# A change to a kernel

A Trainium2 kernel in raw Bass. Each change is traced through the code before it is run; then its result is given, and at the end why.

## The inputs

From the reference program:

~~~python
D_MODEL = 1024
BATCH = 1
SEQ = 512
DEPTH = 1
D_MIX = D_MODEL
HEAD_DIM = 64
ATTN_HEADS = (D_MIX // 2) // HEAD_DIM
ATTN_DIM = ATTN_HEADS * HEAD_DIM
CONV_DIM = D_MIX - ATTN_DIM
CONV_K = 3
IDX_HEADS = 8
IDX_DIM = 64
IDX_SCALE = (IDX_DIM ** -0.5) * (IDX_HEADS ** -0.5)
TOPK_KEYS_MAX = 256
QUERY_BLOCK = 128
ROPE_THETA = 500000.0
ROPE_DIM = HEAD_DIM // 4
N_EXPERTS = 64
TOP_K_EXPERTS = 8
EXPERT_DIM = 256
SHARED_DIM = 256
ROUTED_SCALE = 2.5
DISPATCH_BLOCK = 128
EPS = 1e-6
IN_SPLITS = (CONV_DIM, CONV_DIM, CONV_DIM, ATTN_DIM, ATTN_DIM, ATTN_DIM,
             IDX_HEADS * IDX_DIM, IDX_DIM, IDX_HEADS)
IN_COLS = sum(IN_SPLITS)
DEPTH_2 = 2
CHUNK = 64
Q_BLOCK = 128
N_MIXERS = 2
N_A = (DEPTH_2 + 1) // 2
N_B = DEPTH_2 // 2
MLA_HEADS = 8
MLA_NOPE = 128
MLA_ROPE = 64
MLA_V = 128
MLA_Q_RANK = 384
MLA_KV_RANK = 256
MLA_IN = MLA_Q_RANK + MLA_KV_RANK + MLA_ROPE
ROPE_THETA_2 = 10000.0
DIFF_HEADS = 8
DIFF_HEAD_DIM = 64
DIFF_V = 2 * DIFF_HEAD_DIM
def setup_inputs(seed=0):
    out = dict(first_inputs(seed))
    for name, value in second_inputs(seed + 1).items():
        if name != "x":
            out[name + "_2"] = value
    return out
def setup_inputs(seed=0):
    import zlib
    import numpy as np
    out = dict(_drawn_inputs(seed))
    spreads = {}
    factors = {'q_norm_g': 8.0,
     'k_norm_g': 8.0,
     'kidx_norm_g': 5.12,
     'mla_g_q_2': 8.0,
     'mla_g_kv_2': 8.0,
     'diff_lam_k1_2': 2.908,
     'diff_lam_q2_2': 56.472,
     'diff_lam_k2_2': 200.0,
     'diff_g_sub_2': 70.75}
    for name, (base, spread) in spreads.items():
        noise = np.random.default_rng([zlib.crc32(name.encode()), seed]).standard_normal(out[name].shape)
        drawn = base * np.exp(spread * noise) if base else spread * noise
        out[name] = __import__('jax').numpy.asarray(drawn.astype(out[name].dtype))
    for name, factor in factors.items():
        out[name] = (out[name] * factor).astype(out[name].dtype)
    return out
~~~

## The kernel

This version passes the check below. Parts that the changes do not touch are left out, as marked.

~~~python
from contextlib import ExitStack
import numpy as np
import concourse.bass as bass
from concourse import mybir
ALU = mybir.AluOpType
ACT = mybir.ActivationFunctionType
AX_X = mybir.AxisListType.X
F32 = mybir.dt.float32
F32R = mybir.dt.float32r
I32 = mybir.dt.int32
P = 128
D = 1024
# ... lines 13 to 76 left out
GROUP = 4
ADA_CHUNKS = 48
def build(nc, wstream, wada, cvec, consts, cols, rbias, positions, wexp, wrouter, lists, xT, out, first=True, second=True):
    with ExitStack() as ctx:
# ... lines 81 to 111 left out
        def place(name, shape, at, dt=F32):
# ... lines 113 to 142 left out
        def expert_pair(j, ci):
            return (eraw[:, ER_PLACE[j]:ER_PLACE[j] + 2, :].rearrange("p c n -> p (c n)"),
                    wstream[bass.ds(ci, 2)].rearrange("c p n -> (c p n)").rearrange("(p n) -> p n", p=P))
# ... lines 146 to 211 left out
        def _(pool):
            pool.sem_inc(chunk_used, RING)
            pool.sem_inc(sem("more_used"), ER)
            pool.sem_inc(sem("more_xt"), 1)
            pool.sem_inc(sem("more_y"), 1)
            pool.sem_inc(sem("more_sent"), 2)
            pool.sem_inc(bank_free[0], 1)
            pool.sem_inc(bank_free[1], 1)
# ... lines 220 to 240 left out
        passed_act, passed_pool = sem("passed_act"), sem("passed_pool")
# ... lines 242 to 249 left out
        def linear(name, pattern, loops, units, rhs, evac_act, evac_dve, act_incs=None, before=(), extra_dve=None,
# ... lines 251 to 274 left out
            def looped(eng, body):
                if loops == 1:
                    body(0)
                elif four:
# ... lines 279 to 400 left out
        def layer_norm(per, eps, gain, bias, high=None, low=None, whole_before=None):
            (part, part0), (shift, shift0) = tally("norm_partial", 5), tally("norm_shift", 2)
            (cen, cen0), (a, a0), (added, ad0) = tally("norm_centred", 15), tally("norm_squares", DT + 2), tally("norm_added", 5)
            (b, b0), (used, used0), (var, var0) = tally("norm_sums", 1), tally("norm_squares_used", 1), tally("norm_spread", 1)
# ... lines 405 to 412 left out
            def square(act, m):
# ... lines 414 to 419 left out
                elif m >= 2:
# ... lines 421 to 499 left out
            def finish(whole_now=True, whole_pool=False, fourth=None):
                @stage("pe")
                def _(pe):
# ... lines 503 to 507 left out
                    nc.tensor.matmul(PS[:, SQUARES, :], const("ones"), rstd[:], start=False, stop=True).then_inc(used, 1)
# ... lines 509 to 536 left out
                def _(dve):
# ... lines 538 to 544 left out
                    dve.wait_ge(used, used0 + 1)
# ... lines 546 to 567 left out
        def attention(name, heads, maps, dv, score, values, oh, ol, mask, scale, E_, Pt, S2,
# ... lines 569 to 587 left out
            def _(pe):
# ... lines 589 to 623 left out
                for s in range(n + 3):
# ... lines 625 to 628 left out
                    elif s < n and s % 2 == 0:
# ... lines 630 to 763 left out
        def residual(units, scale=None, gate=None):
            def a(act, u, i, b, g):
                pass
            def d(dve, u, i, b, g):
                unit_wait(dve, g, i, units)
                x = X[:, i * units + u, :]
                if gate is not None:
                    nc.vector.scalar_tensor_tensor(out=x, in0=PS[:, b, :], scalar=gate(u), in1=x,
# ... lines 772 to 776 left out
        def gated(name, loops, sg, a_, ah, al, pairs, units, gate=None, down=None, g0=None, between=None):
# ... lines 778 to 786 left out
            def a(act, u, i, b, g):
# ... lines 788 to 791 left out
                if v % 2 == 0:
# ... lines 793 to 797 left out
                    act.sem_inc(bank_free[b], 1)
                else:
                    act.wait_ge(s_f, i * (reps * pairs) + (n + 1 + f0))
                    act.sem_inc(passed_act, 1)
                    nc.scalar.activation(ah(n, i), a_[:, n % 2, :], ACT.Copy).then_inc(s_h, 1)
            def d(dve, u, i, b, g):
# ... lines 804 to 811 left out
                if gate is not None:
                    gate(dve, r, v // 2, i, a_[:, n % 2, :], s_f)
                else:
                    dve.sem_inc(s_f, 1)
# ... lines 816 to 821 left out
        if first:
# ... lines 823 to 1284 left out
            def wout_ready(pe, k):
                if k < 4:
                    pe.wait_ge(conv_low, k + 1)
                elif k == 4:
# ... lines 1289 to 1314 left out
            linear("wout1", tiles_of(8, 8, 8), 1, 8,
                   lambda k: (CVh[:, k, :], CVl[:, k, :]) if k < 4 else (Oh[:, k - 4, :], Ol[:, k - 4, :]),
                   *residual(8, gate=lambda u: cond[:, 16 + u:17 + u]), k_ready=wout_ready,
# ... lines 1318 to 1325 left out
            IDX = place("IDX", [P, 256], 10496, I32)
            IDXC = place("IDXC", [P, 8], 11008, I32)
            YIXC = place("YIXC", [P, 4], 11016, I32)
# ... lines 1329 to 1476 left out
            def list_places(dve, r):
# ... lines 1478 to 1485 left out
                nc.vector.tensor_scalar(IDX[:].rearrange("p (e r) -> p r e", r=4)[:, r, :], LU[:], -12582912.0, None,
# ... lines 1487 to 1533 left out
            def _(pool):
                pool.wait_ge(sem("gates"), 2)
                pool.sem_inc(passed_pool, 1)
# ... lines 1537 to 1541 left out
                pool.sem_inc(sem("gate_sums"), 1)
                pool.wait_ge(sem("gates"), 3)
                pool.sem_inc(passed_pool, 1)
# ... lines 1545 to 1741 left out
                    pe.wait_ge(ht_split, i * 4 + n + 1)
                    if n:
                        pe.wait_ge(y_ready, i * 4 + n)
                pe.wait_ge(split_done, i * 24 + ci + 1)
                r = slice(c * P, c * P + P)
                for half in range(2):
                    w = slice(half * 512, half * 512 + 512)
                    mm = three_pass(PS[:, 6 + half, :], HHh[:, s, r], HHl[:, s, r], wh[:, ci % RING, w], wl[:, ci % RING, w],
                                    c == 0, c == 1)
                mm.then_inc(chunk_used, 1)
            def act_xt(act, n, i):
                s = n % 2
                act.wait_ge(xt_ps, i * 4 + n + 1)
                if n >= 2:
                    act.wait_ge(chunk_used, i * 24 + up_end(n - 2))
                nc.scalar.activation(XTh[:, s, :], PS[:, 2:4, :].rearrange("p a b -> p (a b)"), ACT.Copy).then_inc(xt_high, 1)
            def dve_xt(dve, n, i):
                s = n % 2
                dve.wait_ge(xt_high, i * 4 + n + 1)
                nc.vector.tensor_tensor(XTl[:, s, :], PS[:, 2:4, :].rearrange("p a b -> p (a b)"),
                                        XTh[:, s, :].bitcast(F32), ALU.subtract).then_inc(xt_split, 1)
            def act_silu(act, n, i):
                s = n % 2
                act.wait_ge(chunk_used, i * 24 + up_end(n))
                nc.scalar.activation(SG[:, s, :], PS[:, s, 0:256], ACT.Silu).then_inc(silu_done, 1)
            def dve_hid(dve, n, i):
                s = n % 2
                dve.wait_ge(gate_at, n + 1)
                dve.wait_ge(silu_done, i * 4 + n + 1)
                nc.vector.scalar_tensor_tensor(out=HG[:, s, :], in0=SG[:, s, :], scalar=GS[:, n % 4:n % 4 + 1],
                                               in1=PS[:, s, 256:512], op0=ALU.mult, op1=ALU.mult).then_inc(hid_full, 1)
            def act_ht(act, n, i):
                s = n % 2
                act.wait_ge(ht_ps, i * 4 + n + 1)
                nc.scalar.activation(HHh[:, s, :], PS[:, 4, 0:256], ACT.Copy).then_inc(ht_high, 1)
            def dve_ht(dve, n, i):
                s = n % 2
                dve.wait_ge(ht_high, i * 4 + n + 1)
                nc.vector.tensor_tensor(HHl[:, s, :], PS[:, 4, 0:256], HHh[:, s, :].bitcast(F32),
                                        ALU.subtract).then_inc(ht_split, 1)
            def act_y(act, n, i):
                s = n % 2
                act.wait_ge(chunk_used, i * 24 + down_end(n))
                if n >= 2:
                    act.wait_ge(y_out[s], i * 32 + 16 * (n // 2))
                nc.scalar.activation(YS[:, s, :], PS[:, 6:8, :].rearrange("p a b -> p (a b)"), ACT.Copy).then_inc(y_ready, 1)
            def gate_column(pool, n):
                s = n % 4
                pool.wait_ge(xg_in[s], 16 * (n // 4 + 1))
                pool.sem_inc(passed_pool, 1)
                if n >= 4:
                    pool.wait_ge(hid_full, n - 3)
                    pool.sem_inc(passed_pool, 1)
                pool.tensor_copy(GS[:, s:s + 1], XG[:, s, D + n:D + n + 1]).then_inc(gate_at, 1)
            def gather(pool, n, i):
                s = n % 4
                if n >= 4:
                    pool.wait_ge(xg_in[s], i * 16 + 16 * (n // 4))
                    pool.sem_inc(passed_pool, 1)
                if n >= 4:
                    pool.wait_ge(xt_ps, i * 4 + n - 3)
                    pool.sem_inc(passed_pool, 1)
                if n >= 4:
                    pool.wait_ge(gate_at, n - 3)
                    pool.sem_inc(passed_pool, 1)
                pool.indirect_dma_start(out=XG[:, s, :], out_offset=None, in_=h2rows,
                                        in_offset=bass.IndirectOffsetOnAxis(ap=IDX[:, 4 * n:4 * n + 1], axis=0),
                                        bounds_check=S - 1, oob_is_err=False).then_inc(xg_in[s], 16)
            def scatter(pool, n, i):
                s = n % 2
                if n >= 2:
                    pool.wait_ge(y_out[s], 16 * (n // 2))
                    pool.sem_inc(passed_pool, 1)
                elif n == 0:
                    pool.wait_ge(sem("sum_zero"), 32 * NB)
                    pool.sem_inc(passed_pool, 1)
                pool.wait_ge(y_ready, i * 4 + n + 1)
                pool.sem_inc(passed_pool, 1)
                pool.indirect_dma_start(out=ysum[s], out_offset=bass.IndirectOffsetOnAxis(ap=IDX[:, 4 * n:4 * n + 1], axis=0),
                                        in_=YS[:, s, :], in_offset=None, bounds_check=S - 1, oob_is_err=False,
# ... lines 1822 to 1828 stand in the diff
            def more_gather(pool, p, code, i=0):
                b = 4 + p % 2
# ... lines 1831 to 1842 stand in the diff
                                        bounds_check=S - 1, oob_is_err=False).then_inc(ov["rows"], 16)
            def more_xt(pe, p, i=0):
                pe.wait_ge(ov["rows"], i * (16 * GROUP) + 16 * (p + 1))
                if isinstance(i, int) and p == 0:
                    pe.wait_ge(xt_split, E)
                for m in range(DT):
                    mm = nc.tensor.transpose(PS[:, 2 + m // 4, (m % 4) * P:(m % 4) * P + P],
                                             XG[:, p % 2, m * P:(m + 1) * P], const("ident"))
                mm.then_inc(ov["xt"], 1)
            def more_xh(act, p, i=0):
                act.wait_ge(ov["xt"], i * GROUP + (p + 2))
                if isinstance(i, int) and p == 0:
                    act.wait_ge(chunk_used, up_end(E - 2))
                nc.scalar.activation(XTh[:, 0, :], PS[:, 2:4, :].rearrange("p a b -> p (a b)"), ACT.Copy).then_inc(ov["xc"], 1)
            def more_xl(dve, p, i=0):
                dve.wait_ge(ov["xc"], i * GROUP + (p + 1))
                nc.vector.tensor_tensor(XTl[:, 0, :], PS[:, 2:4, :].rearrange("p a b -> p (a b)"),
                                        XTh[:, 0, :].bitcast(F32), ALU.subtract).then_inc(ov["xl"], 1)
            def more_high(act, p, c, i=0):
                g = 6 * p + c
                act.wait_ge(expert_arrived[g % ER // 2], i * (96 * GROUP // ER) + (96 * E // ER + 16 * (g // ER + 1)))
                act.wait_ge(ov["used"], i * (6 * GROUP) + (g + ER - RING + 1))
                act.wait_ge(chunk_used, EXPERT1 + RING if g > 2 else EXPERT1 + g + 1)
                nc.scalar.activation(wh[:, g % RING, :], eraw[:, ER_PLACE[g % ER], :], ACT.Copy).then_inc(ov["high"], 1)
            def more_low(dve, p, c, i=0):
                g = 6 * p + c
                dve.wait_ge(ov["high"], i * (6 * GROUP) + (g + 1))
                nc.vector.tensor_tensor(wl[:, g % RING, :], eraw[:, ER_PLACE[g % ER], :],
                                        wh[:, g % RING, :].bitcast(F32), ALU.subtract).then_inc(ov["split"], 1)
            LIST_ROUND = {4 + 3 * x: 2 * ROUNDS + x for x in range(2 * ROUNDS)}
            LIST_APART = {n + 1: q // ROUNDS for n, q in LIST_ROUND.items() if q % ROUNDS == ROUNDS - 1}
            LIST_TURN = {1: 1, **{n + 2: r for n, r in LIST_APART.items()}}
            def steps(eng, first_, step):
                first_()
                for n in range(E - 4):
                    step(n, 0)
                eng.wait_ge(sem("blocks_dma"), 32)
                more[eng.engine] = more_count(eng)
                for n in range(E - 4, E):
                    step(n, 0)
            @stage("pe")
            def _(pe):
                def prologue():
                    pe.wait_ge(bank_free[0], unit_x // 2 + 1)
                    for c in range(4):
                        if c == 2:
                            pe_xt(pe, 1, 0)
                            pe.wait_ge(bank_free[1], unit_x // 2 + 1)
                        pe_up(pe, 0, 0, c)
                def step(n, i):
                    if n + 1 < E:
                        pe_up(pe, n + 1, i, 0)
                    pe_ht(pe, n, i)
                    if n + 1 < E:
                        pe_up(pe, n + 1, i, 1)
                    if n + 2 < E:
                        pe_xt(pe, n + 2, i)
                    elif n + 2 == E:
                        more_xt(pe, 0)
                    if n in LIST_TURN:
                        list_turn(pe, LIST_TURN[n])
                    if n == 1:
                        more_sum(pe)
                    if n + 1 < E:
                        pe_up(pe, n + 1, i, 2)
                        pe_up(pe, n + 1, i, 3)
                    pe_down(pe, n, i, 0)
                    pe_down(pe, n, i, 1)
                steps(pe, prologue, step)
            @stage("act")
            def _(act):
                def split(ci, at):
                    if ci < EXPERT1:
                        split_act(act, ci, at)
                def prologue():
                    act_xt(act, 0, 0)
                    for c in range(4):
                        split(cb + c + AHEAD, 0)
                        if c == 2:
                            act_xt(act, 1, 0)
# ... lines 1923 to 1994 left out
            @stage("pool")
            def _(pool):
                def prologue():
                    pool.wait_ge(sem("places"), 1)
                    pool.wait_ge(h2_low, hl0 + DT)
                    pool.wait_ge(sem("h2_out"), 48)
                    for n in range(4):
                        gather(pool, n, 0)
                    gate_column(pool, 0)
                    more_counts(pool)
                def step(n, i):
                    if n == 4:
                        pool.wait_ge(sem("blocks"), 1)
                        pool.dma_start(blocks, TBI[:]).then_inc(sem("blocks_dma"), 16)
                    if n == 6:
                        pool.wait_ge(sem("blocks_dma"), 16)
                        pool.dma_start(TB[0:1, :], blocks[0:68, :].rearrange("(o p) c -> o (p c)", o=1)).then_inc(sem("blocks_dma"), 16)
                    if n + 1 < E:
                        gate_column(pool, n + 1)
                    if n + 4 < E:
                        gather(pool, n + 4, i)
                    elif n + 2 < E:
                        if n + 4 == E:
                            pool.wait_ge(sem("places"), 4)
                        p = n + 4 - E
                        more_gather(pool, p, pool.value_load(TB[0:1, 3 * p + 1:3 * p + 2], min_val=0, max_val=255))
                    scatter(pool, n, i)
                steps(pool, prologue, step)
            def more_blocks(eng, block_, group_end):
                count = more[eng.engine]
                with ExitStack() as nest:
                    for p in range(GROUP):
                        nest.enter_context(eng.If(count > p))
                        block_(p, 0)
                    nest.enter_context(eng.If(count > GROUP))
                    with eng.Fori(1, (MORE + GROUP) // GROUP) as i:
                        with eng.If(count > i * GROUP):
                            block_(0, i)
                            for p in range(1, GROUP):
                                with eng.If(count > i * GROUP + p):
                                    block_(p, i)
                            group_end()
            @stage("sp")
            def _(sp):
                sp.wait_ge(sem("blocks_dma"), 32)
                more[sp.engine] = more_count(sp)
                def block_(p, i):
                    e = sp.value_load(TB[0:1, bass.ds(i * (3 * GROUP) + 3 * p, 1)] if not isinstance(i, int)
                                      else TB[0:1, 3 * p:3 * p + 1], min_val=0, max_val=E - 1)
                    sp.wait_ge(split_done, EXPERT1 - (p + 1) % 2 * 6)
                    for c in range(0, 6, 2):
                        g = 6 * p + c
                        at = ER_PLACE[g % ER]
                        sp.wait_ge(ov["used"], i * (6 * GROUP) + (g + 2))
                        sp.dma_start(eraw[:, at:at + 2, :], wexp[e, c:c + 2].rearrange("c p n -> p c n")
                                     ).then_inc(expert_arrived[g % ER // 2], 16)
                more_blocks(sp, block_, lambda: sp.sem_inc(passed_sp, 1))
                sp.wait_ge(sem("rows_whole"), 1)
                sp.wait_ge(sem("ya_free"), 1)
                for q in range(4):
                    for s in range(2):
                        sp.dma_start(YF[:, s, q, :, :], ysum[s].rearrange("(b p) (q d) -> q p b d", p=P, q=4)[q]
                                     ).then_inc(ya_in[q], 16)
                with sp.Fori(EXPERT0 // RING + 1, CHUNKS // RING - 6 * E // RING) as i:
                    for c in range(RING):
                        sp.wait_ge(split_done, i * RING + (6 * E + c + 1 - RING))
                        sp.dma_start(raw[:, c, :], wstream[i * RING + (6 * E + c)]).then_inc(raw_arrived[c], 16)
            @stage("pool")
            def _(pool):
                def code_of(p, i):
                    at = 3 * p + 1
                    return pool.value_load(TB[0:1, bass.ds(i * (3 * GROUP) + at, 1)] if not isinstance(i, int)
                                           else TB[0:1, at:at + 1], min_val=0, max_val=255)
                def expert_of(p, i):
                    at = 3 * p
                    return pool.value_load(TB[0:1, bass.ds(i * (3 * GROUP) + at, 1)] if not isinstance(i, int)
                                           else TB[0:1, at:at + 1], min_val=0, max_val=E - 1)
                def more_gate(p, i):
                    b = p % 2
                    if not isinstance(i, int) or p >= 2:
# ... lines 2075 to 2088 stand in the diff
                                            in_=YS[:, p % 2, :], in_offset=None, bounds_check=S - 1, oob_is_err=False,
                                            compute_op=ALU.add).then_inc(ov["out"], 16)
                    with pool.If(more[pool.engine] > i * GROUP + (p + 1)):
                        pool.wait_ge(ov["rows"], i * (16 * GROUP) + 16 * (p + 3))
                        pool.sem_inc(passed_pool, 1)
                    pool.wait_ge(ov["out"], i * (16 * GROUP) + 16 * (p + 1))
                    pool.sem_inc(ov["sent"], 1)
                pool.wait_ge(ov["rows"], 32)
                more_gate(0, 0)
                more_blocks(pool, block_, lambda: pool.sem_inc(passed_pool, 1))
                for s in range(2):
                    pool.wait_ge(y_out[s], 16 * E // 2)
                pool.sem_inc(sem("rows_whole"), 1)
            @stage("pe")
            def _(pe):
                def block_(p, i):
                    pe.wait_ge(ov["xl"], i * GROUP + (p + 1))
                    for c in range(6):
                        g = 6 * p + c
                        if c == 4:
                            more_xt(pe, p + 1, i)
                            pe.wait_ge(ov["hid"], i * GROUP + (p + 1))
                            for f in range(2):
                                mm = nc.tensor.transpose(PS[:, 4, f * P:(f + 1) * P], HG[:, 0, f * P:(f + 1) * P],
                                                         const("ident"))
                            mm.then_inc(ov["ht"], 1)
                            pe.wait_ge(ov["hl"], i * GROUP + (p + 1))
                            pe.wait_ge(y_ready, E)
                            pe.wait_ge(ov["y"], i * GROUP + (p + 1))
                        pe.wait_ge(ov["split"], i * (6 * GROUP) + (g + 1))
                        for kk in range(2):
                            w = slice(kk * 512, kk * 512 + 512)
                            wgh, wgl = wh[:, g % RING, w], wl[:, g % RING, w]
                            if c < 4:
                                r = slice((2 * c + kk) * P, (2 * c + kk) * P + P)
                                mm = three_pass(PS[:, 0, :], XTh[:, 0, r], XTl[:, 0, r], wgh, wgl,
                                                c + kk == 0, c + kk == 4)
                            else:
                                r = slice((c - 4) * P, (c - 3) * P)
                                mm = three_pass(PS[:, 6 + kk, :], HHh[:, 0, r], HHl[:, 0, r], wgh, wgl, c == 4, c == 5)
                        mm.then_inc(ov["used"], 1)
                more_blocks(pe, block_, lambda: pe.sem_inc(passed_pe, 1))
            @stage("act")
            def _(act):
                def block_(p, i):
                    for c in range(2, 6):
                        more_high(act, p, c, i)
                    act.wait_ge(ov["used"], i * (6 * GROUP) + (6 * p + 4 + ER))
                    nc.scalar.activation(SG[:, 0, :], PS[:, 0, 0:256], ACT.Silu).then_inc(ov["silu"], 1)
                    act.wait_ge(ov["ht"], i * GROUP + (p + 1))
                    nc.scalar.activation(HHh[:, 0, :], PS[:, 4, 0:256], ACT.Copy).then_inc(ov["hc"], 1)
                    more_xh(act, p + 1, i)
                    with act.If(more[act.engine] > i * GROUP + (p + 1)):
                        for c in range(2):
                            more_high(act, p + 1, c, i)
                    act.wait_ge(ov["used"], i * (6 * GROUP) + (6 * p + 6 + ER))
                    for s in range(2):
                        act.wait_ge(y_out[s], 16 * E // 2)
                    act.wait_ge(ov["sent"], i * GROUP + (p + 1))
                    nc.scalar.activation(YS[:, p % 2, :], PS[:, 6:8, :].rearrange("p a b -> p (a b)"), ACT.Copy).then_inc(ov["y"], 1)
                more_blocks(act, block_, lambda: act.sem_inc(passed_act, 1))
                for c in range(AHEAD):
                    split_act(act, EXPERT1 + c)
            @stage("dve")
            def _(dve):
                def block_(p, i):
                    for c in range(2, 6):
                        more_low(dve, p, c, i)
                    dve.wait_ge(ov["silu"], i * GROUP + (p + 1))
                    dve.wait_ge(ov["gate"], i * GROUP + (p + 1))
                    nc.vector.scalar_tensor_tensor(out=HG[:, 0, :], in0=SG[:, 0, :], scalar=GS[:, 4 + p % 2:5 + p % 2],
                                                   in1=PS[:, 0, 256:512], op0=ALU.mult, op1=ALU.mult).then_inc(ov["hid"], 1)
                    dve.wait_ge(ov["hc"], i * GROUP + (p + 1))
                    nc.vector.tensor_tensor(HHl[:, 0, :], PS[:, 4, 0:256], HHh[:, 0, :].bitcast(F32),
                                            ALU.subtract).then_inc(ov["hl"], 1)
                    more_xl(dve, p + 1, i)
                    with dve.If(more[dve.engine] > i * GROUP + (p + 1)):
                        for c in range(2):
                            more_low(dve, p + 1, c, i)
                more_blocks(dve, block_, lambda: dve.sem_inc(passed_dve, 1))
# ... lines 2169 to 2206 left out
            def _(pool):
                for q in range(1, 4):
                    pool.wait_ge(ya_in[q], 32)
                    pool.sem_inc(passed_pool, 1)
# ... lines 2211 to 2730 left out
~~~

## The check

Each version is built for the chip and then run in the instruction-level simulator with its race detector on. The run must end, and the outputs must be finite and agree with the reference within bounds. A version can fail by a data race, a semaphore race, a deadlock, NaN or inf, wrong values, a read of memory that it has not written, or a refusal by the build. The simulator fills memory that was never written with NaN and refuses most reads of bytes that still belong to an earlier tile.

## Change 1, to the kernel above

~~~diff
--- before.py
+++ after.py
@@ -1822,7 +1822,7 @@
                                         compute_op=ALU.add).then_inc(y_out[s], 16)
             ya_in = [sem(f"ya_in{q}") for q in range(4)]
             ov = {x: sem("more_" + x) for x in ("rows", "xt", "xc", "xl", "high", "split", "silu", "hid", "ht", "hc", "hl",
-                                               "y", "out", "sent", "used", "gate")}
+                                               "y", "out", "sent", "used", "gate", "code", "place")}
             more = {}
             def more_count(eng):
                 return eng.value_load(TB[0:1, 2:3], min_val=0, max_val=MORE)
@@ -1831,12 +1831,13 @@
                 if not isinstance(i, int) or p >= 2:
                     pool.wait_ge(ov["rows"], i * (16 * GROUP) + 16 * (p - 1))
                     pool.sem_inc(passed_pool, 1)
-                pool.tensor_copy(IDXC[:, b:b + 1], IDX[:, bass.ds(code, 1)])
-                pool.drain()
+                pool.tensor_copy(IDXC[:, b:b + 1], IDX[:, bass.ds(code, 1)]).then_inc(ov["code"], 1)
                 if isinstance(i, int) and p < 2:
                     pool.wait_ge(xt_ps, E - 3 + p)
                 else:
                     pool.wait_ge(ov["xt"], i * GROUP + p)
+                pool.sem_inc(passed_pool, 1)
+                pool.wait_ge(ov["code"], i * GROUP + p + 1)
                 pool.sem_inc(passed_pool, 1)
                 pool.indirect_dma_start(out=XG[:, p % 2, :], out_offset=None, in_=h2rows,
                                         in_offset=bass.IndirectOffsetOnAxis(ap=IDXC[:, b:b + 1], axis=0),
@@ -2075,14 +2076,16 @@
                         pool.wait_ge(ov["hid"], i * GROUP + (p - 1))
                         pool.sem_inc(passed_pool, 1)
                     pool.tensor_copy(GS[:, 4 + b:5 + b], XG[:, b, bass.ds(expert_of(p, i) + D, 1)]).then_inc(ov["gate"], 1)
-                    pool.drain()
+                    pool.wait_ge(ov["gate"], i * GROUP + p + 1)
+                    pool.sem_inc(passed_pool, 1)
                 def block_(p, i):
                     y = 2 + p % 2
-                    pool.tensor_copy(YIXC[:, y:y + 1], IDX[:, bass.ds(code_of(p, i), 1)])
-                    pool.drain()
+                    pool.tensor_copy(YIXC[:, y:y + 1], IDX[:, bass.ds(code_of(p, i), 1)]).then_inc(ov["place"], 1)
                     with pool.If(more[pool.engine] > i * GROUP + (p + 1)):
                         more_gate(p + 1, i)
                         more_gather(pool, p + 2, code_of(p + 2, i), i)
+                    pool.wait_ge(ov["place"], i * GROUP + (p + 1))
+                    pool.sem_inc(passed_pool, 1)
                     pool.wait_ge(ov["y"], i * GROUP + (p + 2))
                     pool.sem_inc(passed_pool, 1)
                     pool.indirect_dma_start(out=ysum[0], out_offset=bass.IndirectOffsetOnAxis(ap=YIXC[:, y:y + 1], axis=0),
~~~

### Trace

1. The hunks in order.
 - Hunk 1 adds the names "code" and "place" to `ov`, so two semaphores, `more_code` and `more_place`.
 - Hunk 2 (`more_gather`) gives the copy into `IDXC[:, b:b + 1]` an increment of `ov["code"]` and removes `pool.drain()`. It puts a `passed_pool` increment and a wait on `ov["code"]` for `i * GROUP + p + 1` after the `xt` wait, before the indirect load.
 - Hunk 3a (`more_gate`) replaces the drain with a wait on `ov["gate"]` for `i * GROUP + p + 1`.
 - Hunk 3b (`block_`) gives the `YIXC` copy an increment of `ov["place"]`, drops the drain, and waits for `i * GROUP + (p + 1)` after the `If`, before the accumulating scatter.

2. Hunk 1. Do the new names collide or overflow? `sem("more_" + x)` makes `more_code` and `more_place`; `sem("places")` is another name, and no printed line uses either new one. The core has 256 semaphores, of which some are reserved. The total is formed in left-out lines, so no printed line says how near it is.

3. Hunk 2, the count of `code`. Do the waits match the increments?
 - `more_gather` runs in `step` at n = E-4 (p = 0) and n = E-3 (p = 1). At n = E-2 the test `n + 2 < E` fails. The counts reach 1 and 2; the waits are 1 and 2.
 - Block 0 calls p = 2: count 3, wait 3. Block 1 calls p = 3: count 4, wait 4. Block 3 with i = 0 calls p = 5: count 6, wait 6.
 - In the loop, i = 1, block 0 calls p = 2: the seventh call, wait 4 + 2 + 1 = 7.
 - In general, global block g makes call g + 3 and waits for g + 3. The nested `If`s guarantee that every earlier block ran its inner `If`, since `count` exceeds the later index. If a block's inner `If` is false, no later block runs.
 The wait is exact: it cannot pass on an earlier copy, and it is never too high.

4. Does the indirect load read `IDXC` only after the copy? The wait on `code` stands directly before `indirect_dma_start`, and the increment is attached to the copy. The Trainium skill, on GPSIMD, ties a write's completion to the data having landed in SBUF, so an increment on the copy is a completion signal. The read is ordered.

5. Could the next copy overwrite `IDXC[:, b]` while an older load still reads it? Column 4 serves p = 0, 2, 4. The copy for p = 2 waits `ov["rows"]` for 16 * 1, which with two loads in flight could be met by mixed increments. The line `pool.wait_ge(ov["rows"], 32)` stands before any block, however. Each block that issues load p + 2 ends with a wait for `16 * (p + 3)`, the total of all issued loads. No load is in flight when the copy for p >= 2 runs.

6. The removed drain in `more_gather` also completed earlier Pool work. Which earlier accesses need that? The load for p = 0 writes `XG[:, 0, :]`, whose column `D + E - 4` was read by `gate_column(pool, E - 4)` at step E-5. The ordinary `gather` waits `gate_at` for `n - 3` for this; `more_gather` has no such wait. The `xt_ps` wait for E-3 covers only the transposes.
 What remains is the Pool queue: gate copy E-4, gate copy E-3, then the `IDXC` copy, whose completion is waited. Is that enough? The Trainium skill's TensorE page calls GPSIMD per-Q7 strict FIFO, and its GPSIMD page says a core starts the next instruction when it has finished its share of the previous one, while an instruction completes only when all eight cores are done. So completion of the `IDXC` copy means that every core has finished the earlier gate copies, reads included. For p = 1, slot 1 was read by gate copy E-3, again before the second `IDXC` copy. The order holds by that chain; it is the thinnest one in this change, since no semaphore on `gate_at` states it.

7. The same place in the blocks: load p + 2 writes `XG[:, p % 2]`, read by gate copy p. That copy is now waited on `ov["gate"]` in its own `more_gate`. The transposes of that slot are covered by `ov["xt"]` for `i * GROUP + p + 2`: one increment at the start plus p + 1 from `more_xt`. Gate copy p + 1 reads the other slot.

8. Hunk 3a, the count of `gate`. `more_gate(0, 0)` makes count 1, wait 1. Block 0 calls p = 1: count 2, wait 2. Block 3 calls p = 4 with i = 0: count 5, wait 5. With i = 1, block 0 calls p = 1: count 6, wait 4 + 1 + 1 = 6. Does the wait depend on anything but Pool itself? The copy stands just before it and depends on `hid` as before. The DVE wait on the same semaphore does not lower it. No cycle arises.

9. Hunk 3b. `place` rises once per block: block 0 waits 1, block 3 waits 4, i = 1 block 0 waits 5. Increment and wait both lie outside the inner `If`, so a last block with a false `If` still meets it. Is `YIXC[:, y]` safe between? Columns 2 and 3 alternate, and each block ends with `pool.wait_ge(ov["out"], ... 16 * (p + 1))`, so the earlier scatter has finished reading. `YIXC` lies at 11016 and `IDXC` fills 11008 to 11015, so the copies inside the `If` touch other bytes. The scatter comes after the wait.

10. Could the delayed waits hang? `more_gather` still waits for `xt` as before, and the copy before it needs nothing later. In `block_`, `YIXC` completes on its own while the `If` runs. The `y` wait follows as before. Nothing new blocks Pool on another engine.

11. Do the new operands build? `i * GROUP + p + 1` with a loop value adds a second integer to an expression of the form `i * GROUP + p`, which `more_gather` already waits on. `.then_inc` on a Pool copy already stands on the gate copy. The copies of int32 columns are unchanged. Each new wait is followed by a `passed_pool` increment.

12. Weighing. The three counts are exact on first, middle and last trips, and every reader of `IDXC`, `GS` and `YIXC` has a completion wait on the writer. The riskiest access is the load into `XG[:, p % 2, :]` for p = 0 and 1, over bytes that the last gate copies read. It is closed by `pool.wait_ge(ov["code"], i * GROUP + p + 1)` through Pool's in-order completion. The semaphore total stays unseen. A pass is forecast, with a data race at step 6 as the main residue.

Verdict before the run: it passes the check (chance of passing: 82 in 100).

### Result

The version failed with a semaphore race.

~~~text
SemaphoreRace: PE (I-5809) waits for semaphore $186 more_rows >= 16, which can be met by Pool (I-20949) (incremented it to 16) and also by Pool (I-20982) (incremented it to 32): on hardware the wait may pass after either.
~~~

## Trying a fix

The message says that PE's wait for `more_rows` >= 16 can be met at 16 or at 32. Only `more_xt(pe, 0)` waits for 16 on PE, in step E-2. Pool issues load 0 in step E-4 and load 1 in step E-3. Load 1 waits only for `xt_ps` of E-2 and for `code` of 2, neither of which follows PE's wait or load 0's completion. Increments of both loads can therefore mix to 16 while `XG[:, 0, :]` is incomplete. The removed `pool.drain()` in `more_gather` was the only ordering taken away between the loads, so it likely kept them apart. A repair can put load 1 after load 0's full increment. Waiting for `16 * p` in `more_gather` does this without tying Pool to PE, and makes the later calls exact too.

~~~diff
--- before.py
+++ after.py
@@ -1829,6 +1829,6 @@
             def more_gather(pool, p, code, i=0):
                 b = 4 + p % 2
-                if not isinstance(i, int) or p >= 2:
-                    pool.wait_ge(ov["rows"], i * (16 * GROUP) + 16 * (p - 1))
+                if not isinstance(i, int) or p >= 1:
+                    pool.wait_ge(ov["rows"], i * (16 * GROUP) + 16 * p)
                     pool.sem_inc(passed_pool, 1)
                 pool.tensor_copy(IDXC[:, b:b + 1], IDX[:, bass.ds(code, 1)]).then_inc(ov["code"], 1)
~~~

Load 1 now starts after all 16 increments of load 0, so the increment to 32 follows those PE counted. Call p has exactly p + 4i earlier loads: p = 2 waits 32, p = 5 waits 80, and i = 1 with p = 2 waits 96. All are already issued, so no deadlock arises. The residue is a hidden data race where a drain also covered earlier Pool accesses, such as the gate columns of `XG`. Chance of passing: 85 in 100.

The patched version passed the check.

The pass confirms that ordering load 1 after load 0 removes the race; the patched version was not run on a chip. "Load 1 waits only for" is false: Pool also passes `xg_in`, `hid_full`, `y_out` and `y_ready` waits between the loads, none raised by load 0 or by work that follows PE's wait. The patch is a cure. It gives up the overlap of loads 0 and 1; for p >= 2 the higher counts were already met and hold nothing back.

## Why change 1 failed

With two DMAs that increment one semaphore, an increment that a wait did not count is safe only when ordered after the wait or after the increments it counted; the second load's was neither. That the checker took the old `pool.drain()` as completing the first load is inferred from the results.

A chip could be harmed (not run): the Trainium skill, on DMA, says two transfers in flight on one semaphore can fill a count early. PE would then transpose stale `XG[:, 0, :]`.

The trace in hindsight. Step 5 is right about the `IDXC` copies but stopped short. It saw that a wait on `ov["rows"]` "with two loads in flight could be met by mixed increments", but tested only Pool's own wait and closed with `pool.wait_ge(ov["rows"], 32)`. That line protects Pool's later copies and does nothing for PE's wait. Listing every wait on `ov["rows"]` would have shown this.

Step 6 asked what else the removed drain completed, yet looked only at the gate copies reading `XG`. It never asked whether the first indirect load, issued one step before, was among that earlier work. Step 7 checked the slots of later loads, again not the value of `rows`. Step 12 consequently forecast a pass, which was wrong, and named a data race as the main residue; the patched version leaves that chain of step 6 as it was, and the check passed it.

The counts in steps 3, 8 and 9 recount correctly, but an exact count for `code` says nothing about `rows`.

To carry over. When a drain between two DMAs that increment one semaphore is replaced by a wait on a compute copy, list every engine's wait on that semaphore and find what still puts the second DMA's increment after that wait, or after the increments that the wait counts.
